# A change to a kernel

A Trainium2 kernel in raw Bass. Each change is traced through the code before it is run; then its result is given, and at the end why.

## The inputs

From the reference program:

~~~python
D_MODEL = 1024
BATCH = 1
SEQ = 512
DEPTH = 2
GRID_W = 64
N_FOURIER_GROUPS = 4
FOURIER_GROUP_DIM = 128
D_FOURIER = N_FOURIER_GROUPS * FOURIER_GROUP_DIM
N_Q_HEADS = 8
N_KV_HEADS = 2
HEAD_DIM = 64
D_ATTN = N_Q_HEADS * HEAD_DIM
D_KV = N_KV_HEADS * HEAD_DIM
ROPE_AXIS_DIM = HEAD_DIM // 2
ROPE_THETA = 10000.0
Q_BLOCK = 128
D_GATE = D_MODEL
SPLITS = [D_FOURIER,
          D_FOURIER + D_ATTN,
          D_FOURIER + D_ATTN + D_KV,
          D_FOURIER + D_ATTN + 2 * D_KV,
          D_FOURIER + D_ATTN + 2 * D_KV + D_GATE]
D_IN_PROJ = D_FOURIER + D_ATTN + 2 * D_KV + 2 * D_GATE
PEER_HEADS = 8
PEER_N_KEYS = 128
PEER_N_EXPERTS = PEER_N_KEYS * PEER_N_KEYS
PEER_TOPK = 16
PEER_QUERY_DIM = 256
PEER_HALF = PEER_QUERY_DIM // 2
PEER_TOKEN_BLOCK = 128
DEEPNORM_ALPHA = (2.0 * DEPTH) ** 0.25
DEEPNORM_BETA = (8.0 * DEPTH) ** -0.25
LN_EPS = 1e-5
RMS_EPS = 1e-6
kernel_name = "hybrid_fnet_gqa_peer_deepnorm_encoder"
_drawn_inputs = setup_inputs
def setup_inputs(seed: int = 0) -> dict:
    key = jax.random.key(seed)
    ks = jax.random.split(key, 20)
    nrm = jax.random.normal
    f32 = jnp.float32
    x = nrm(ks[0], (BATCH, SEQ, D_MODEL), f32)
    ln0_g = 1.0 + 0.02 * nrm(ks[1], (D_MODEL,), f32)
    ln0_b = 0.02 * nrm(ks[2], (D_MODEL,), f32)
    w_in = nrm(ks[3], (DEPTH, D_MODEL, D_IN_PROJ), f32) * D_MODEL ** -0.5
    b_gate = 0.01 * nrm(ks[4], (DEPTH, 2, D_MODEL), f32)
    q_norm_g = 1.0 + 0.02 * nrm(ks[5], (DEPTH, HEAD_DIM), f32)
    k_norm_g = 1.0 + 0.02 * nrm(ks[6], (DEPTH, HEAD_DIM), f32)
    w_branch_fourier = nrm(ks[7], (DEPTH, D_FOURIER, D_MODEL), f32) * D_FOURIER ** -0.5
    w_branch_attn = nrm(ks[8], (DEPTH, D_ATTN, D_MODEL), f32) * D_ATTN ** -0.5
    w_out = nrm(ks[9], (DEPTH, D_MODEL, D_MODEL), f32) * (DEEPNORM_BETA * D_MODEL ** -0.5)
    ln1_g = 1.0 + 0.02 * nrm(ks[10], (DEPTH, D_MODEL), f32)
    ln1_b = 0.02 * nrm(ks[11], (DEPTH, D_MODEL), f32)
    peer_w_query = nrm(ks[12], (DEPTH, D_MODEL, PEER_HEADS * PEER_QUERY_DIM), f32) * D_MODEL ** -0.5
    peer_sub_keys = nrm(ks[13], (DEPTH, PEER_HEADS, 2, PEER_N_KEYS, PEER_HALF), f32) * PEER_HALF ** -0.5
    peer_u = nrm(ks[14], (DEPTH, PEER_N_EXPERTS, D_MODEL), f32) * D_MODEL ** -0.5
    peer_v = nrm(ks[15], (DEPTH, PEER_N_EXPERTS, D_MODEL), f32) * (DEEPNORM_BETA * PEER_HEADS ** -0.5)
    ln2_g = 1.0 + 0.02 * nrm(ks[16], (DEPTH, D_MODEL), f32)
    ln2_b = 0.02 * nrm(ks[17], (DEPTH, D_MODEL), f32)
    return {"x": x, "ln0_g": ln0_g, "ln0_b": ln0_b, "w_in": w_in, "b_gate": b_gate,
            "q_norm_g": q_norm_g, "k_norm_g": k_norm_g,
            "w_branch_fourier": w_branch_fourier, "w_branch_attn": w_branch_attn,
            "w_out": w_out, "ln1_g": ln1_g, "ln1_b": ln1_b,
            "peer_w_query": peer_w_query, "peer_sub_keys": peer_sub_keys,
            "peer_u": peer_u, "peer_v": peer_v, "ln2_g": ln2_g, "ln2_b": ln2_b}
def setup_inputs(seed=0):
    import zlib
    import numpy as np
    out = dict(_drawn_inputs(seed))
    spreads = {}
    factors = {'b_gate': 8.0, 'q_norm_g': 8.0, 'k_norm_g': 8.0}
    for name, (base, spread) in spreads.items():
        noise = np.random.default_rng([zlib.crc32(name.encode()), seed]).standard_normal(out[name].shape)
        drawn = base * np.exp(spread * noise) if base else spread * noise
        out[name] = __import__('jax').numpy.asarray(drawn.astype(out[name].dtype))
    for name, factor in factors.items():
        out[name] = (out[name] * factor).astype(out[name].dtype)
    return out
~~~

## The kernel

This version passes the check below. Parts that the changes do not touch are left out, as marked.

~~~python
from contextlib import ExitStack
import concourse.bass as bass
from concourse import mybir
F32 = mybir.dt.float32
F32R = mybir.dt.float32r
F16 = mybir.dt.float16
U32 = mybir.dt.uint32
ALU = mybir.AluOpType
ACT = mybir.ActivationFunctionType
AX_X = mybir.AxisListType.X
P = 128
S, D, DEPTH = 512, 1024, 2
TB, KD = S // P, D // P
# ... lines 14 to 16 left out
NORMED = HEADS + KV_HEADS
QKV = (HEADS + 2 * KV_HEADS) * HD
RH, KEYS, TOPK = 8, 128, 16
ALPHA = (2.0 * DEPTH) ** 0.25
LN_EPS, RMS_EPS = 1e-5, 1e-6
SCALE = float(HD) ** -0.5
LOWEST = -3.0e38
GATE_SCALE = 2.0 ** 15
# ... lines 25 to 30 left out
P_Q, P_XF, P_KV, P_DFT = 0, 2, 4, 5
P_GF, P_WF, P_GA, P_WA, P_OUT = 6, 10, 12, 16, 18
P_QUERY, P_TAB = 22, 30
NP = P_TAB + 4 * NG
EG = 14
E_BEFORE = 12
# ... lines 37 to 66 left out
C_IDENT, C_IOTA, C_DFT, C_COS, C_SIN = 0, 128, 256, 512, 768
N_CONST = 1024
class Tally:
    def __init__(self, sem, pre, per):
        self.sem, self.pre, self.per = sem, pre, per
    def at(self, layer, n):
        return self.pre + layer * self.per + n
class Chain:
    def __init__(self, eng, sem, base):
        self.eng, self.sem, self.base, self.n = eng, sem, base, 0
    def mark(self, ins):
        self.n += 1
        ins.then_inc(self.sem, 1)
        return self.n
    def wait(self, n=None):
        self.eng.wait_ge(self.sem, self.base + (self.n if n is None else n))
# ... lines 83 to 85 left out
def build(nc, x, stream, keys, ln0, ln1, ln2, qk_gain, gate_bias, consts, out):
    ctx = ExitStack()
    with ctx:
        def sb(name, shape, dt=F32):
            return ctx.enter_context(nc.sbuf_tensor(name, shape, dt))
        def sem(name):
            return ctx.enter_context(nc.semaphore(name))
        def tally(name, pre, per):
            return Tally(sem(name), pre, per)
        X = sb("X", [P, TB, D])
        XTh = sb("XTh", [P, KD, S], F32R)
        XTl = sb("XTl", [P, KD, S], F32R)
# ... lines 98 to 100 left out
        C = sb("C", [P, N_CONST])
        LNP = sb("LNP", [P, 2, D])
        QKG = sb("QKG", [P, 2, HD])
        GB = sb("GB", [P, 2, KD])
        stats = sb("stats", [P, TB, 2, 6])
        mv = sb("mv", [P, TB, 2])
        rs = sb("rs", [P, 4, TB * NORMED])
# ... lines 108 to 193 left out
        Wh = [overlay(f"Wh{i}", kib, [P, CG, S], F32R) for i, kib in enumerate((16, 0))]
        Wl = [overlay(f"Wl{i}", kib, [P, CG, S], F32R) for i, kib in enumerate((32, 8))]
        gate = [overlay(f"gate{i}", kib, [P, S, CG]) for i, kib in enumerate((80, 56))]
        acts_in = [overlay(f"acts_in{i}", 72 - 8 * i, [P, CG, S]) for i in range(2)]
        bank = [ctx.enter_context(nc.psum_tensor(f"bank{i}", [P, S], F32)) for i in range(8)]
        early_acts = nc.dram_tensor("early_acts", [EG * CG, P, S], F32, kind="Internal").ap()
        dense = nc.dram_tensor("dense_gates", [NG, P, S, CG], F32, kind="Internal").ap()
        landed = [sem(f"landed{i}") for i in range(LANDINGS)]
        high_part = tally("high_part", 0, 2 * (NS - A_PIECES - 2 * SG))
        high_within = tally("high_within", 0, 2 * A_PIECES)
# ... lines 204 to 209 stand in the diff
        key_in = tally("key_in", 0, 16)
        x_normed = tally("x_normed", TB, 2 * TB)
        xt_bank = tally("xt_bank", TB, 4 * TB)
        xt_high = tally("xt_high", TB, 4 * TB)
        xt_low = tally("xt_low", TB, 4 * TB)
        root_in = tally("root_in", 2, 6)
        root_out = tally("root_out", 2, 6)
# ... lines 217 to 296 left out
        gate_tail = tally("gate_tail", 0, 2)
        acc_zero = tally("acc_zero", 0, 1)
# ... lines 299 to 306 stand in the diff
        went_on = sem("went_on")
        FILL = [("gf", m) for m in range(KD)] + [("wf", m) for m in range(KD)] + [("ga", m) for m in range(KD)]
# ... lines 309 to 348 left out
        TURN_LOW, TURN_HIGH = [0, 1, 2, 3], [4, 5, 6, 7]
        TURN_WITHIN = {(1, 1): 2, (0, 2): 3}
# ... lines 351 to 354 left out
        def _(sp):
            flat = stream.rearrange("l n p w -> (l n) p w")
            for s in range(LANDINGS):
# ... lines 358 to 367 stand in the diff
                        sp.wait_ge(split.sem, r * (2 * LANDINGS) + 2 * (s - LANDINGS + 1 + ahead))
                        sp.dma_start(landing[s][:], flat[r * LANDINGS + s]).then_inc(landed[s], 16)
            def wide_rows(l, n):
                quarters = flat[l * NP + P_OUT + 2 * n:l * NP + P_OUT + 2 * n + 2]
                for s in range(LANDINGS):
                    sp.wait_ge(split.sem, split.at(l, 2 * (P_OUT + 2 * n + s - LANDINGS + 1)))
                    sp.dma_start(landing[s][:].rearrange("p (c w) -> p c w", c=2),
                                 quarters[:, :, s * PIECE // 2:(s + 1) * PIECE // 2].rearrange("c p w -> p c w")
                                 ).then_inc(landed[s], 16)
            def seven_pieces(l):
                def up_piece(k, s):
                    n = S_FIRST + 2 * k + s
                    sp.wait_ge(split.sem, split.at(l, 2 * (n - LANDINGS + 1)))
                    sp.dma_start(landing[s][:], flat[4 * k + (l * NP + P_UV + 4 + 2 * s)]).then_inc(landed[s], 16)
                def down_piece(k, s):
                    sp.dma_start(vraw[s][:].rearrange("p c w -> p (c w)"),
                                 flat[4 * k + (l * NP + P_UV + 5 + 2 * s)]).then_inc(v_landed[s].sem, 16)
                def plain_piece(n, s, piece):
                    sp.wait_ge(split.sem, split.at(l, 2 * (n + s - LANDINGS + 1)))
                    sp.dma_start(landing[s][:], flat[l * NP + piece]).then_inc(landed[s], 16)
# ... lines 388 to 391 left out
                for s in range(2):
                    sp.wait_ge(spilled[s].sem, spilled[s].at(l, 16 * (S // 64)))
                sp.wait_ge(gate_tail.sem, gate_tail.at(l, 2))
                for s in range(2):
                    down_piece(0, s)
                with sp.Fori(0, SG - 1) as k:
                    up_piece(k + 1, 0)
                    up_piece(k + 1, 1)
                    sp.wait_ge(v_low.sem, v_low.at(l, 7 * k + (P4 + 1)))
                    down_piece(k + 1, 0)
                    sp.wait_ge(v_low.sem, v_low.at(l, 7 * k + 7))
# ... lines 403 to 408 left out
            for l in range(DEPTH):
# ... lines 410 to 412 left out
                    wide_rows(l, n)
                rounds((l * NP + P_OUT + 4) // LANDINGS, (l * NP + P_VA) // LANDINGS, fewer)
# ... lines 415 to 427 stand in the diff
                return x[:, h * PIECE // 2:(h + 1) * PIECE // 2]
            def by_chunks(x, h):
                return x[:].rearrange("p (c h w) -> p h c w", c=2, h=2)[:, h]
# ... lines 431 to 437 stand in the diff
                    pool.sem_inc(went_on, 1)
                    for h in range(2):
                        if sevens is not None:
                            pool.wait_ge(seven_done.sem, seven_done.at(l, sevens[s][h]))
# ... lines 442 to 447 stand in the diff
                for s in range(LANDINGS):
                    pool.wait_ge(landed[s], 16)
# ... lines 450 to 455 stand in the diff
                    pool.sem_inc(went_on, 1)
                    for h in range(2):
                        pool.wait_ge(high_within.sem, high_within.at(l, r * (2 * LANDINGS) + (2 * s + h + 1 - 2 * A_FIRST)))
                        low_half(s, h)
            def seven_lows(l, k):
# ... lines 461 to 464 left out
                def down_low(i):
                    pool.wait_ge(v_high.sem, v_high.at(l, 7 * k + (i + 1)))
                    nc.gpsimd.tensor_tensor(unit(part_l, i), block_of(*UNIT_BLOCK[i]), unit(part_h, i).bitcast(F32),
                                            ALU.subtract).then_inc(v_low.sem, 1)
                def table_sum(n, lows, out, left, right):
# ... lines 470 to 472 left out
                    nc.gpsimd.tensor_tensor(block_of(*out), block_of(*left), block_of(*right),
                                            ALU.subtract).then_inc(t_added.sem, 1)
                b11, b12, b21, b22 = (0, 0), (0, 1), (1, 0), (1, 1)
                pool.sem_inc(went_on, 1)
# ... lines 477 to 489 left out
            def pieces_of(l):
                with pool.Fori(1, P_OUT // LANDINGS) as r:
                    split_round(l, r, 0)
                for n in range(2):
                    split_round(l, P_OUT // LANDINGS + n, 0, by_chunks)
                for s in range(LANDINGS):
                    for h in range(2):
                        pool.sem_inc(went_on, 1)
                        pool.wait_ge(high_part.sem, high_part.at(l, 2 * (P_QUERY + s) + h + 1))
                        low_half(s, h)
                with pool.Fori(P_QUERY // LANDINGS + 1, A_FIRST // LANDINGS) as r:
                    split_round(l, r, 0)
# ... lines 502 to 505 left out
                split_round(l, S_DOWN // LANDINGS, A_PIECES + 2 * SG, in_two,
                            [[7 * SG - 7 + (P4 + 1), 7 * SG - 7 + (P7 + 1)], [7 * SG, 7 * SG]])
                with pool.Fori(S_DOWN // LANDINGS + 1, NS // LANDINGS) as r:
                    split_round(l, r, A_PIECES + 2 * SG)
# ... lines 510 to 520 stand in the diff
                act.wait_ge(root_in.sem, count)
                nc.scalar.activation(rs[:, 1, cols], rs[:, 0, cols], ACT.Sqrt).then_inc(root_out.sem, 1)
            def xt_parts(tbs, banks, at, order=by_block):
                for i, (tb, h) in enumerate(order(tbs)):
                    act.wait_ge(xt_bank.sem, at(i + 1))
                    nc.scalar.copy(XTh[:, 4 * h:4 * h + 4, tb * P:(tb + 1) * P],
# ... lines 527 to 542 stand in the diff
                act.dma_start(LNP[:], ln1[l].partition_broadcast(P)).then_inc(ln_in.sem, 16)
                act.dma_start(QKG[:], qk_gain[l].partition_broadcast(P)).then_inc(par_in.sem, 16)
                act.dma_start(GB[:], gate_bias[l]).then_inc(par_in.sem, 16)
                for tb in range(TB):
                    act.wait_ge(used.sem, used.at(l, P_Q + 2))
                    nc.scalar.copy(qkv[:, tb, 0:S], bank[tb][:]).then_inc(q_copied.sem, 1)
                root(root_in.at(l, 1), slice(0, TB * HEADS))
                for c in range(GROUPS):
                    act.wait_ge(used.sem, used.at(l, P_XF + c // 2 + 1))
                    nc.scalar.copy(xfT[:, c, :], bank[XF_BANK[c]][:]).then_inc(xf_copied.sem, 1)
                for h in range(2):
                    act.wait_ge(used.sem, used.at(l, P_KV + 1))
                    nc.scalar.copy(qkv[:, 2 * h:2 * h + 2, S:QKV],
# ... lines 556 to 563 left out
                for g in range(GROUPS):
# ... lines 565 to 571 left out
                    nc.scalar.copy(sines[:, g, :], bank[SIN_BANK[g]][:, 0:HALF]).then_inc(sines_copied.sem, 1)
                def fill_gates(u):
                    for i, (kind, m) in enumerate(FILL):
# ... lines 575 to 577 left out
                        dst, w, done = (Gf, 0, gatef) if kind == "gf" else (Ga, 1, gatea)
                        nc.scalar.activation(dst[:, m, :], bank[6 + i % 2][:], ACT.Sigmoid,
                                             bias=GB[:, w, m:m + 1]).then_inc(done.sem, 1)
                def stack_copy(i):
                    act.wait_ge(qk_turned.sem, qk_turned.at(l, i + 1))
                    dst = stacked(i)
                    nc.scalar.copy(dst, bank[i % 6][0:dst.shape[0], :]).then_inc(qk_copied.sem, 1)
# ... lines 585 to 611 left out
                for u in range(32):
# ... lines 613 to 615 left out
                    nc.scalar.activation(prob[:, u % 2, :], bank[u % 2][:], ACT.Exp, bias=att[:, 1, u:u + 1],
                                         scale=SCALE, accum_out=att[:, 2, u:u + 1]).then_inc(exped.sem, 1)
# ... lines 618 to 698 left out
                for tb in range(TB):
                    act.wait_ge(route_turned.sem, route_turned.at(l, tb + 1))
                    ts = slice(tb * P, (tb + 1) * P)
# ... lines 702 to 704 left out
                    nc.scalar.activation(wth[:, ts], bank[4 + tb][:, 2 * P:3 * P], ACT.Copy,
                                         scale=GATE_SCALE).then_inc(w_split.sem, 1)
                early_piece(E_BEFORE - 1, 0, True)
                high_ahead(0, E_BEFORE + 1)
                def gate_block(b):
                    for k in range(2):
                        act.wait_ge(spilled[k].sem, spilled[k].at(l, 16 * b))
                        for q in range(8):
                            act.wait_ge(gated.sem, gated.at(l, 16 * b + (8 * k + q + 1)))
                            dst = spill[:, k, :, 4 * q:4 * q + 4, :].rearrange("p g t j -> p t g j")
# ... lines 715 to 724 left out
                def early_half(b, c):
                    slot = (2 * E_BEFORE + c) % 4
                    piece = E_BEFORE + c // 2
# ... lines 728 to 783 left out
                def seven_group(k, par, last):
                    def multiplied(n):
                        return seven_done.sem, seven_done.at(l, 7 * k + n)
                    def added(n):
# ... lines 788 to 850 left out
                for par in range(2):
                    down_highs(EG - 2 + par, par, (used.sem, used.at(l, S_DOWN + 2 * (EG - 2 + par))), None)
# ... lines 853 to 862 stand in the diff
            def inv_root(ch, n_out, cols):
                v, r0 = rs[:, 2, cols], rs[:, 1, cols]
                a, r = rs[:, 0, cols], rs[:, 3, cols]
                nc.vector.reciprocal(a, v).then_inc(root_in.sem, 1)
                dve.wait_ge(root_out.sem, n_out)
                ch.link(nc.vector.scalar_tensor_tensor(out=a, in0=v, scalar=-0.5, in1=r0, op0=ALU.mult, op1=ALU.mult))
                ch.link(nc.vector.tensor_tensor(a, a, r0, ALU.mult))
# ... lines 870 to 876 stand in the diff
                    ch.mark(nc.vector.bn_aggr(mv[:, tb, :], stats[:, tb, :, :].rearrange("p a b -> p (a b)")))
# ... lines 878 to 909 stand in the diff
                for i, (tb, h) in enumerate(order(tbs)):
                    dve.wait_ge(xt_high.sem, at(i + 1))
                    part = XTh[:, 4 * h:4 * h + 4, tb * P:(tb + 1) * P].bitcast(F32)
                    nc.vector.tensor_tensor(XTl[:, 4 * h:4 * h + 4, tb * P:(tb + 1) * P],
                                            bank[banks[i]][:].rearrange("p (k t) -> p k t", k=4),
                                            part, ALU.subtract).then_inc(xt_low.sem, 1)
            pre = Chain(dve, dve_step, 0)
            for pair in range(2):
                for tb in (2 * pair, 2 * pair + 1):
# ... lines 919 to 927 stand in the diff
            with dve.Fori(0, DEPTH) as l:
                dve.sem_clear(dve_step)
                ch = Chain(dve, dve_step, 0)
                def gained(w):
                    g4 = QKG[:, w, :].rearrange("p (r c d) -> p r c d", r=2, c=2)
                    cos_g, sin_g = tables[:, w, 0, :, :], tables[:, w, 1, :, :]
                    ch.mark(nc.vector.tensor_tensor(cos_g, cos, QKG[:, w, :].unsqueeze(1).broadcast_to([P, TB, HD]),
                                                    ALU.mult))
                    for c in range(2):
                        half = [x.rearrange("p t (r c d) -> p t r c d", r=2, c=2)[:, :, :, c, :] for x in (sin_g, sin)]
                        ch.mark(nc.vector.tensor_tensor(
                            half[0], half[1], g4[:, :, 1 - c, :].unsqueeze(1).broadcast_to([P, TB, 2, HD // 4]), ALU.mult))
                def norm_heads(a, b, first, turn, n_root):
# ... lines 941 to 1038 left out
                for u in range(32):
# ... lines 1040 to 1045 left out
                    nc.vector.tensor_scalar(prob[:, u % 2, :], prob[:, u % 2, :], attr[:, u:u + 1], None,
                                            ALU.mult).then_inc(prob_ready.sem, 1)
                    if u in Y_UNITS:
                        g = Y_UNITS.index(u)
                        dve.wait_ge(y_high.sem, y_high.at(l, g + 1))
                        nc.vector.tensor_tensor(yTl[:, g, :], yf[:, g, :], yTh[:, g, :].bitcast(F32),
                                                ALU.subtract).then_inc(y_low.sem, 1)
# ... lines 1053 to 1056 left out
                def mixed_rest(m):
                    dve.wait_ge(mixed_high.sem, mixed_high.at(l, m + 1))
                    nc.vector.tensor_tensor(XTl[:, m, :], bank[m % 4][:], XTh[:, m, :].bitcast(F32),
                                            ALU.subtract).then_inc(mixed_low.sem, 1)
                dve.wait_ge(yf_gated.sem, yf_gated.at(l, KD))
                for m in range(KD):
# ... lines 1063 to 1065 left out
                    nc.vector.tensor_tensor(mix, mix, Ga[:, m, :], ALU.mult).then_inc(ya_gated.sem, 1)
                    dve.wait_ge(ya_gated.sem, ya_gated.at(l, m + 1))
                    nc.vector.tensor_tensor(mix, mix, Gf[:, m, :], ALU.add).then_inc(mixed.sem, 1)
# ... lines 1069 to 1071 left out
                for tb in range(TB):
                    dve.wait_ge(*first_ready(l, tb))
                    xs = X[:, tb, 0:S]
                    nc.vector.scalar_tensor_tensor(out=xs, in0=xs, scalar=ALPHA, in1=bank[4 + tb][:],
                                                   op0=ALU.mult, op1=ALU.add).then_inc(resid.sem, 1)
                    dve.wait_ge(resid.sem, resid.at(l, tb + 1))
                    half_stats(ch, tb, 0)
                for pair in range(2):
                    for tb in (2 * pair, 2 * pair + 1):
                        dve.wait_ge(*rows_ready(l, 0, tb, P_OUT + 4))
                        xs = X[:, tb, S:D]
                        nc.vector.scalar_tensor_tensor(out=xs, in0=xs, scalar=ALPHA, in1=bank[tb][:],
# ... lines 1084 to 1090 stand in the diff
                    n0 = ch.n
                    for half in (0, 8):
                        for tb in range(TB):
                            ch.wait(ch.n - (TB - 1) if ch.n - n0 >= TB else n0)
                            ch.mark(nc.vector.max(vals(tb)[:, half:half + 8], scores(tb)))
                        for tb in range(TB):
                            ch.wait(ch.n - (TB - 1))
                            ch.mark(nc.vector.max_index(idx(tb)[:, half:half + 8], vals(tb)[:, half:half + 8],
                                                        scores(tb)))
                        if half == 0:
                            for tb in range(TB):
                                ch.wait(ch.n - (TB - 1))
                                ch.mark(nc.vector.match_replace(scores(tb), vals(tb)[:, 0:8], scores(tb), LOWEST))
                for h in range(RH):
                    dve.wait_ge(ks_copied.sem, ks_copied.at(l, h + 1))
                    dve.sem_inc(went_on, 1)
# ... lines 1107 to 1109 left out
                    ch.wait()
                    for n in (1, 2, 3, 4, 0):
                        rows, wide = (1 << n if n < 4 else 1), TOPK >> n
# ... lines 1113 to 1120 left out
                    ch.wait()
                    dve.sem_inc(went_on, 1)
                    dve.wait_ge(head_cut.sem, head_cut.at(l, h + 1))
                    dve.sem_inc(went_on, 1)
                    best(LEVELS[-1] + 1, lambda tb: cand[:, tb, :], lambda tb: sv[:, tb, h, :],
                         lambda tb: pos[:, tb, h, :])
                ch.wait()
                s3 = sv[:].rearrange("p t h k -> p (t h) k")
                ch.link(nc.vector.tensor_copy(gsum[:, 0, :].unsqueeze(2), s3[:, :, 0:1]))
                nc.vector.tensor_tensor(s3, s3, gsum[:, 0, :].unsqueeze(2).broadcast_to([P, TB * RH, TOPK]),
                                        ALU.subtract).then_inc(sv_shifted.sem, 1)
# ... lines 1132 to 1167 left out
                for tb in range(TB):
                    dve.wait_ge(route_copied.sem, route_copied.at(l, tb + 1))
                    dve.wait_ge(w_split.sem, w_split.at(l, tb + 1))
                    ts = slice(tb * P, (tb + 1) * P)
# ... lines 1172 to 1317 left out
                def gather_seven(group, half, step):
                    dst, j = [(x12, 0), (x21, 0), (x12, 1), (x21, 1), (x22, 0), (x22, 1)][2 * step + half]
                    dve.wait_ge(seven_added.sem, seven_added.at(l, 7 * SG))
                    dve.wait_ge(y_added.sem, y_added.at(l, 4 * group + (2 * half + 1)))
                    nc.vector.tensor_tensor(dst[:, j, :], dst[:, j, :], acc[:, j, :], ALU.add).then_inc(acc_step.sem, 1)
# ... lines 1323 to 1344 left out
                def last_half(tb, h):
# ... lines 1346 to 1351 left out
                    rows = bank[2 * tb + h][:]
                    nc.vector.tensor_tensor(rows, X[:, tb, h * S:(h + 1) * S], rows, ALU.add).then_inc(y_resid.sem, 1)
# ... lines 1354 to 1359 left out
                        last_stats(tb, h, 2 * h + tb + 1)
                norm_root(ch, 0, root_out.at(l, 5), ln_in.at(l, 32))
                steps = ch.n
                with dve.If_lt(dve.to_reg(l), DEPTH - 1):
# ... lines 1364 to 1370 stand in the diff
                for tb in (2, 3):
                    with dve.If_lt(dve.to_reg(l), DEPTH - 1):
                        low_parts([tb - 2], TURN_LOW[2 * tb - 4:2 * tb - 2], lambda n: xt_high.at(l, 3 * TB + 2 * tb - 4 + n))
# ... lines 1374 to 1387 stand in the diff
                nc.tensor.matmul(dst, sth, mvh, start=first, stop=False)
                nc.tensor.matmul(dst, sth, mvl, start=False, stop=False)
                return nc.tensor.matmul(dst, stl, mvh, start=False, stop=last)
            def turn_x(tbs, banks, normed, low=None, order=by_block):
                for i, (tb, h) in enumerate(order(tbs)):
                    if h == 0:
                        pe.wait_ge(x_normed.sem, normed(tb + 1))
                    if low is not None:
                        pe.wait_ge(xt_low.sem, low(i))
                    for k in range(4):
                        c = 4 * h + k
                        ins = nc.tensor.transpose(bank[banks[i]][:, k * P:(k + 1) * P],
# ... lines 1400 to 1406 stand in the diff
                    pe.wait_ge(split.sem, split.at(l, 2 * n + (half + 1)))
                    return part_h[slot], part_l[slot]
                def columns(n, banks, kc, movh, movl):
                    for c, b in enumerate(banks):
                        if c % (len(banks) // 2) == 0:
                            ph, pl = piece(n, n % 2, c // (len(banks) // 2))
                        for k in range(kc):
                            w = slice((c * kc + k) * P, (c * kc + k + 1) * P)
# ... lines 1415 to 1434 stand in the diff
                    columns(P_XF + n, [bank[XF_BANK[2 * n]], bank[XF_BANK[2 * n + 1]]], KD, XTh, XTl)
                for tb in range(TB):
                    pe.wait_ge(q_copied.sem, q_copied.at(l, tb // 2 + 1))
                    for k in range(KD):
                        if k % (KD // 2) == 0:
                            ph, pl = piece(P_KV, P_KV % 2, k // (KD // 2))
                        ts, w = slice(tb * P, (tb + 1) * P), slice(k * 256, (k + 1) * 256)
# ... lines 1442 to 1447 stand in the diff
                                           dft[:, 0:P], start=True, stop=True)
                ins.then_inc(chan_done.sem, 1)
                pe.wait_ge(q_copied.sem, q_copied.at(l, TB))
# ... lines 1451 to 1458 left out
                ph, pl = piece(P_DFT, P_DFT % 2, 1)
# ... lines 1460 to 1497 left out
                def filler():
                    n = P_GF
                    for i, (kind, m) in enumerate(FILL):
# ... lines 1501 to 1507 left out
                        if m % (per // 2) == 0:
                            ph, pl = piece(n, n % 2, m % per // (per // 2))
# ... lines 1510 to 1564 left out
                for m in range(KD):
                    n = P_WA + m // 4
                    if m % 2 == 0:
                        ph, pl = piece(n, n % 2, m % 4 // 2)
# ... lines 1569 to 1575 left out
                def out_rows(dst, n, tb, midway=None):
                    ph, pl = piece(P_OUT + n, (P_OUT + n) % 2)
                    ph, pl = [x[:].rearrange("p (c k w) -> p c k w", c=2, k=4) for x in (ph, pl)]
                    for k in range(4):
# ... lines 1580 to 1583 left out
                        kk = n % 2 * 4 + k
                        if n < 2 and tb == 0:
                            pe.wait_ge(mixed_low.sem, mixed_low.at(l, kk + 1))
                        ts = slice(tb * P, (tb + 1) * P)
# ... lines 1588 to 1607 left out
                for pair in range(2):
                    if pair == 1:
                        turn_x([3], [6, 7], lambda n: x_normed.at(l, n), lambda i: xt_low.at(l, TB + i + 3))
                    for h in range(2):
                        if pair == 0 and h == 1:
                            pe.wait_ge(resid.sem, resid.at(l, 4 + TB))
                        ts = slice(pair * 2 * P, (pair + 1) * 2 * P)
                        for f in range(2):
                            ph, pl = piece(P_QUERY + h, (P_QUERY + h) % 2, f)
# ... lines 1617 to 1673 left out
                def dense_gates(b, first):
                    for q in range(16):
# ... lines 1676 to 1679 left out
                        for t in range(4):
                            dst = bank[4 + q % 4][:, t * P:(t + 1) * P]
# ... lines 1682 to 1694 left out
                def up(half, n, slot, bank_free):
                    for c in (2 * half, 2 * half + 1):
                        ph, pl = piece(n, slot, c % 2)
# ... lines 1698 to 1703 left out
                def weighed_rows(dst, wh, wl, n, slot, tb, before_last=None):
                    ph, pl = piece(n, slot)
                    for c in range(CG):
# ... lines 1707 to 1710 left out
                        ts, w = slice(tb * P, (tb + 1) * P), slice(c * S, (c + 1) * S)
# ... lines 1712 to 1726 left out
                def seven_products(k, par, i):
# ... lines 1728 to 1730 left out
                    for j in range(2):
                        ts = slice(j * P, (j + 1) * P)
# ... lines 1733 to 1784 left out
def shape_tables():
# ... lines 1786 to 1801 left out
    scale = 1.0 / np.sqrt(float(S * P))
    pos_dft = np.zeros((P, PIECE))
    for a in range(2):
        rows = b[a * P:(a + 1) * P]
# ... lines 1806 to 1817 left out
    consts, pos_dft = shape_tables()
# ... lines 1819 to 1865 left out
~~~

## The check

Each version is built for the chip and then run in the instruction-level simulator with its race detector on. The run must end, and the outputs must be finite and agree with the reference within bounds. A version can fail by a data race, a semaphore race, a deadlock, NaN or inf, wrong values, a read of memory that it has not written, or a refusal by the build. The simulator fills memory that was never written with NaN and refuses most reads of bytes that still belong to an earlier tile.

## Change 1, to the kernel above

~~~diff
--- before.py
+++ after.py
@@ -204,6 +204,8 @@
         split = tally("split", 0, 2 * NS)
         used = tally("used", 0, NS)
         x_in = [sem(f"x_in{tb}") for tb in range(TB)]
+        gains_in = sem("gains_in")
+        ident_in = sem("ident_in")
         const_in = sem("const_in")
         ln_in = tally("ln_in", 16, 32)
         par_in = tally("par_in", 0, 32)
@@ -299,8 +301,11 @@
         acc_step = tally("acc_step", 0, 6)
         first_halves = tally("first_halves", 0, 3)
         y_resid = tally("y_resid", 0, 2 * TB)
+        x_banked = sem("x_banked")
+        rooted = tally("rooted", 1, 1)
         x_centred = sem("x_centred")
         x_scaled = sem("x_scaled")
+        x_last = sem("x_last")
         x_out = sem("x_out")
         out_done = sem("out_done")
         dve_step = sem("dve_step")
@@ -358,10 +363,11 @@
                 for tb in (2 * s, 2 * s + 1):
                     sp.dma_start(X[:, tb, :], x[tb * P:(tb + 1) * P]).then_inc(x_in[tb], 16)
                 if s == 0:
-                    sp.dma_start(LNP[:], ln0.partition_broadcast(P)).then_inc(ln_in.sem, 16)
+                    sp.dma_start(LNP[:, 0:1], ln0[0:1].partition_broadcast(P)).then_inc(gains_in, 16)
+                    sp.dma_start(C[:, 0:C_IOTA], consts[:, 0:C_IOTA]).then_inc(ident_in, 16)
+                    sp.dma_start(LNP[:, 1:2], ln0[1:2].partition_broadcast(P)).then_inc(ln_in.sem, 16)
                 sp.dma_start(landing[s][:], flat[s]).then_inc(landed[s], 16)
-                if s == 0:
-                    sp.dma_start(C[:], consts).then_inc(const_in, 16)
+            sp.dma_start(C[:, C_IOTA:], consts[:, C_IOTA:]).then_inc(const_in, 16)
             def rounds(first, end, ahead):
                 with sp.Fori(first, end) as r:
                     for s in range(LANDINGS):
@@ -415,13 +421,13 @@
                 seven_pieces(l)
                 rounds((l * NP + P_VA) // LANDINGS, (l * NP + P_UV) // LANDINGS, fewer + (S_DOWN + 4 - P_VA))
                 begin = (l + 1) * NP // LANDINGS
-            for tb in range(TB):
-                if tb < TB - 1:
-                    sp.wait_ge(x_out, tb + 1)
-                else:
-                    sp.wait_ge(x_normed.sem, x_normed.at(DEPTH - 1, TB + 1))
+            for tb, added in enumerate((1, 2, 4)):
+                sp.wait_ge(x_out, added)
                 sp.dma_start(out[tb * P:(tb + 1) * P], X[:, tb, :]).then_inc(out_done, 16)
-            sp.wait_ge(out_done, 16 * TB)
+            sp.wait_ge(x_last, 1)
+            sp.dma_start(out[3 * P:4 * P, 0:S], X[:, 3, 0:S]).then_inc(out_done, 16)
+            sp.wait_ge(out_done, 16 * (TB + 1))
+        TAIL_ROWS = [(0, slice(0, D)), (1, slice(0, D)), (2, slice(0, S)), (2, slice(S, D))]
         @block.gpsimd
         def _(pool):
             def in_two(x, h):
@@ -431,7 +437,7 @@
             def low_half(s, h, halves=in_two):
                 nc.gpsimd.tensor_tensor(halves(part_l[s], h), halves(landing[s], h), halves(part_h[s], h).bitcast(F32),
                                         ALU.subtract).then_inc(split.sem, 1)
-            def split_round(l, r, skipped, halves=in_two, sevens=None):
+            def split_round(l, r, skipped, halves=in_two, sevens=None, last_after=None):
                 for s in range(LANDINGS):
                     pool.wait_ge(landed[s], l * (8 * NS) + (r * 16 + 16))
                     pool.wait_ge(used.sem, used.at(l, r * LANDINGS + (s - SPLITS + 1)))
@@ -442,6 +448,8 @@
                         nc.gpsimd.tensor_scalar(halves(part_h[s], h), halves(landing[s], h), 1.0, 0.0, ALU.mult,
                                                 ALU.add).then_inc(high_part.sem, 1)
                         pool.wait_ge(high_part.sem, high_part.at(l, r * (2 * LANDINGS) + (2 * (s - skipped) + h + 1)))
+                        if (s, h) == (1, 1) and last_after is not None:
+                            pool.wait_ge(rooted.sem, last_after)
                         low_half(s, h, halves)
             def first_round():
                 pool.wait_ge(x_normed.sem, 2)
@@ -450,6 +458,8 @@
                     pool.sem_inc(went_on, 1)
                     for h in range(2):
                         pool.wait_ge(high_part.sem, 2 * s + h + 1)
+                        if (s, h) == (1, 1):
+                            pool.wait_ge(rooted.sem, 1)
                         low_half(s, h)
             def low_round(l, r):
                 for s in range(LANDINGS):
@@ -510,11 +520,11 @@
             first_round()
             pieces_of(0)
             with pool.Fori(1, DEPTH) as l:
-                split_round(l, 0, 0)
+                split_round(l, 0, 0, last_after=rooted.at(l, 0))
                 pieces_of(l)
-            for tb in range(TB - 1):
-                pool.wait_ge(x_scaled, tb + 1)
-                nc.gpsimd.tensor_tensor(X[:, tb, :], X[:, tb, :], LNP[:, 1, :], ALU.add).then_inc(x_out, 1)
+            for n, (tb, w) in enumerate(TAIL_ROWS):
+                pool.wait_ge(x_scaled, n + 1)
+                nc.gpsimd.tensor_tensor(X[:, tb, w], X[:, tb, w], LNP[:, 1, w], ALU.add).then_inc(x_out, 1)
         @block.scalar
         def _(act):
             def root(count, cols):
@@ -527,16 +537,25 @@
                                    bank[banks[i]][:].rearrange("p (k t) -> p k t", k=4)).then_inc(xt_high.sem, 1)
             for k in range(2):
                 act.sem_inc(spilled[k].sem, 16)
+            def scaled_rows(tb, w, n_centred):
+                act.wait_ge(x_centred, n_centred)
+                nc.scalar.activation(X[:, tb, w], X[:, tb, w], ACT.Copy, scale=rs[:, 3, tb:tb + 1]).then_inc(x_scaled, 1)
             def first_highs(s):
                 act.wait_ge(landed[s], 16)
                 for h in range(2):
                     w = slice(h * PIECE // 2, (h + 1) * PIECE // 2)
                     nc.scalar.copy(part_h[s][:, w], landing[s][:, w]).then_inc(high_part.sem, 1)
+            def row_to_banks(tb):
+                act.wait_ge(x_in[tb], 16)
+                for h in range(2):
+                    nc.scalar.copy(bank[2 * tb + h][:], X[:, tb, h * S:(h + 1) * S]).then_inc(x_banked, 1)
             root(1, slice(0, 2))
             first_highs(0)
             xt_parts([0, 1], TURN_LOW, lambda n: n)
             first_highs(1)
+            row_to_banks(2)
             root(2, slice(2, 4))
+            row_to_banks(3)
             with act.Fori(0, DEPTH) as l:
                 xt_parts([2, 3], TURN_HIGH, lambda n: xt_bank.at(l, n))
                 act.wait_ge(x_normed.sem, x_normed.at(l, 0))
@@ -853,10 +872,14 @@
                 root(root_in.at(l, 5), slice(0, 2))
                 with act.If_lt(act.to_reg(l), DEPTH - 1):
                     xt_parts([0, 1], TURN_LOW, lambda n: xt_bank.at(l, 3 * TB + n))
+                with act.If_eq(act.to_reg(l), DEPTH - 1):
+                    for tb in range(2):
+                        scaled_rows(tb, slice(0, D), 2 * tb + 2)
                 root(root_in.at(l, 6), slice(2, 4))
-            for tb in range(TB - 1):
-                act.wait_ge(x_centred, tb + 1)
-                nc.scalar.activation(X[:, tb, :], X[:, tb, :], ACT.Copy, scale=rs[:, 3, tb:tb + 1]).then_inc(x_scaled, 1)
+            for h in range(2):
+                scaled_rows(2, slice(h * S, (h + 1) * S), 4 + h + 1)
+            act.wait_ge(x_last, 2)
+            act.dma_start(out[3 * P:4 * P, S:D], X[:, 3, S:D]).then_inc(out_done, 16)
         @block.vector
         def _(dve):
             dve.sem_inc(seven_added.sem, 7)
@@ -870,7 +893,7 @@
                 ch.link(nc.vector.scalar_tensor_tensor(out=r, in0=a, scalar=1.5, in1=r0, op0=ALU.add, op1=ALU.mult))
             def half_stats(ch, tb, h, rows=None):
                 ch.mark(nc.vector.bn_stats(stats[:, tb, h, :], X[:, tb, h * S:(h + 1) * S] if rows is None else rows))
-            def norm_root(ch, pair, n_root, n_par):
+            def norm_root(ch, pair, n_root, n_par=None):
                 ch.wait()
                 cols = slice(2 * pair, 2 * pair + 2)
                 for tb in (2 * pair, 2 * pair + 1):
@@ -878,32 +901,42 @@
                 ch.wait()
                 ch.link(nc.vector.tensor_scalar(rs[:, 2, cols], mv[:, cols, 1], LN_EPS, None, ALU.add))
                 inv_root(ch, n_root, cols)
-                dve.wait_ge(ln_in.sem, n_par)
-                dve.sem_inc(went_on, 1)
-            def centred(ch, tb, to_x):
-                halves = [(bank[2 * tb + h][:], slice(h * S, (h + 1) * S)) for h in range(2)]
-                for rows, w in halves:
-                    ch.mark(nc.vector.scalar_tensor_tensor(out=X[:, tb, w] if to_x else rows, in0=rows,
-                                                           scalar=mv[:, tb, 0:1], in1=LNP[:, 0, w],
-                                                           op0=ALU.subtract, op1=ALU.mult))
-                ch.wait()
-                return halves
+                if n_par is not None:
+                    dve.wait_ge(ln_in.sem, n_par)
+                    dve.sem_inc(went_on, 1)
+            def banks_of(tb):
+                return [(bank[2 * tb + h][:], slice(h * S, (h + 1) * S)) for h in range(2)]
+            def centre(dst, rows, tb, w):
+                return nc.vector.scalar_tensor_tensor(out=dst, in0=rows, scalar=mv[:, tb, 0:1], in1=LNP[:, 0, w],
+                                                      op0=ALU.subtract, op1=ALU.mult)
+            def scale_and_shift(rows, tb, w):
+                return nc.vector.scalar_tensor_tensor(out=X[:, tb, w], in0=rows, scalar=rs[:, 3, tb:tb + 1],
+                                                      in1=LNP[:, 1, w], op0=ALU.mult, op1=ALU.add)
             def normed_banks(ch, tbs):
                 for tb in tbs:
-                    for rows, w in centred(ch, tb, False):
-                        ins = nc.vector.scalar_tensor_tensor(out=X[:, tb, w], in0=rows, scalar=rs[:, 3, tb:tb + 1],
-                                                             in1=LNP[:, 1, w], op0=ALU.mult, op1=ALU.add)
+                    for rows, w in banks_of(tb):
+                        ch.mark(centre(rows, rows, tb, w))
+                    ch.wait()
+                    for rows, w in banks_of(tb):
+                        ins = scale_and_shift(rows, tb, w)
                     ins.then_inc(x_normed.sem, 1)
-            def centred_rows(ch, tbs):
+            def centred_rows(tbs):
                 for tb in tbs:
-                    centred(ch, tb, True)
-                    dve.sem_inc(x_centred, 1)
-            def layer_norm(ch, pair, n_root, n_par):
-                norm_root(ch, pair, n_root, n_par)
-                for tb in (2 * pair, 2 * pair + 1):
+                    for rows, w in banks_of(tb):
+                        centre(X[:, tb, w], rows, tb, w).then_inc(x_centred, 1)
+            def last_rows(ch, tb):
+                for rows, w in banks_of(tb):
+                    ch.mark(centre(rows, rows, tb, w))
+                ch.wait()
+                for rows, w in banks_of(tb):
+                    scale_and_shift(rows, tb, w).then_inc(x_last, 1)
+            def normed_rows(ch, tbs, bias_in=None):
+                for tb in tbs:
                     xb = X[:, tb, :]
                     ch.link(nc.vector.scalar_tensor_tensor(out=xb, in0=xb, scalar=mv[:, tb, 0:1], in1=LNP[:, 0, :],
                                                            op0=ALU.subtract, op1=ALU.mult))
+                    if bias_in is not None:
+                        dve.wait_ge(ln_in.sem, bias_in)
                     nc.vector.scalar_tensor_tensor(out=xb, in0=xb, scalar=rs[:, 3, tb:tb + 1], in1=LNP[:, 1, :],
                                                    op0=ALU.mult, op1=ALU.add).then_inc(x_normed.sem, 1)
             def low_parts(tbs, banks, at, order=by_block):
@@ -919,9 +952,15 @@
                     dve.wait_ge(x_in[tb], 16)
                     half_stats(pre, tb, 0)
                     half_stats(pre, tb, 1)
-                layer_norm(pre, pair, pair + 1, 16)
+                norm_root(pre, pair, pair + 1)
                 if pair == 0:
+                    dve.wait_ge(gains_in, 16)
+                    normed_rows(pre, (0, 1), 16)
                     low_parts([0, 1], TURN_LOW, lambda n: n)
+            dve.sem_inc(rooted.sem, 1)
+            for tb in (2, 3):
+                dve.wait_ge(x_banked, 2 * (tb - 1))
+                normed_banks(pre, (tb,))
             low_parts([2, 3], TURN_HIGH, lambda n: xt_high.at(0, n))
             dve.wait_ge(const_in, 16)
             pre.link(nc.vector.tensor_copy(iota2[:], iota.unsqueeze(2).broadcast_to([P, KEYS, 2])))
@@ -1084,7 +1123,8 @@
                                                        op0=ALU.mult, op1=ALU.add).then_inc(resid.sem, 1)
                         dve.wait_ge(resid.sem, resid.at(l, 4 + tb + 1))
                         half_stats(ch, tb, 1)
-                    layer_norm(ch, pair, root_out.at(l, 3 + pair), ln_in.at(l, 16))
+                    norm_root(ch, pair, root_out.at(l, 3 + pair), ln_in.at(l, 16))
+                    normed_rows(ch, (2 * pair, 2 * pair + 1))
                     low_parts([2 * pair, 2 * pair + 1], [4, 5, 6, 7], lambda n: xt_high.at(l, TB + TB * pair + n),
                               by_half if pair == 0 else by_block)
                 def best(width, scores, vals, idx):
@@ -1364,7 +1404,7 @@
                     normed_banks(ch, (0, 1))
                 ch.n = steps
                 with dve.If_eq(dve.to_reg(l), DEPTH - 1):
-                    centred_rows(ch, (0, 1))
+                    centred_rows((0, 1))
                 for tb in (2, 3):
                     last_half(tb, 0)
                     last_stats(tb, 0, tb + 3)
@@ -1374,14 +1414,15 @@
                     last_half(tb, 1)
                     last_stats(tb, 1, tb + 5)
                 norm_root(ch, 1, root_out.at(l, 6), ln_in.at(l, 32))
+                dve.sem_inc(rooted.sem, 1)
                 steps = ch.n
                 with dve.If_lt(dve.to_reg(l), DEPTH - 1):
                     normed_banks(ch, (2, 3))
                     low_parts([2, 3], TURN_HIGH, lambda n: xt_high.at(l, 4 * TB + n))
                 ch.n = steps
                 with dve.If_eq(dve.to_reg(l), DEPTH - 1):
-                    centred_rows(ch, (2,))
-                    normed_banks(ch, (3,))
+                    centred_rows((2,))
+                    last_rows(ch, 3)
         @block.tensor
         def _(pe):
             def product(dst, sth, stl, mvh, mvl, first, last):
@@ -1400,7 +1441,7 @@
                                                   X[:, tb, c * P:(c + 1) * P], ident)
                     ins.then_inc(xt_bank.sem, 1)
             pe.sem_inc(seven_done.sem, 1)
-            pe.wait_ge(const_in, 16)
+            pe.wait_ge(ident_in, 16)
             turn_x([0, 1], TURN_LOW, lambda n: n)
             with pe.Fori(0, DEPTH) as l:
                 def piece(n, slot, half=0):
@@ -1415,20 +1456,24 @@
                             ins = product(b[:], ph[:, w], pl[:, w], movh[:, k, :], movl[:, k, :],
                                           k == 0, k == kc - 1)
                     ins.then_inc(used.sem, 1)
-                for pair in range(2):
+                def by_rows(a):
+                    return [(tb, k) for tb in (a, a + 1) for k in range(4)]
+                def by_piece_halves(a):
+                    return [(tb, 2 * h + k) for h in range(2) for tb in (a, a + 1) for k in range(2)]
+                for pair, steps in enumerate((by_piece_halves(0), by_rows(2))):
                     for n in range(2):
                         ph, pl = piece(P_Q + n, (P_Q + n) % 2)
-                        for tb in (2 * pair, 2 * pair + 1):
-                            pe.wait_ge(xt_low.sem, xt_low.at(l, 2 * tb + 1 + n - TB))
-                            for k in range(4):
-                                if k == 2:
-                                    piece(P_Q + n, (P_Q + n) % 2, 1)
-                                if k == 2 and (n, tb) in TURN_WITHIN:
-                                    rows = TURN_WITHIN[n, tb]
-                                    turn_x([rows], TURN_HIGH[2 * rows - 4:2 * rows - 2], lambda m: x_normed.at(l, m - TB))
-                                kk, ts, w = 4 * n + k, slice(tb * P, (tb + 1) * P), slice(k * S, (k + 1) * S)
-                                ins = product(bank[tb][:], XTh[:, kk, ts], XTl[:, kk, ts], ph[:, w], pl[:, w],
-                                              kk == 0, kk == KD - 1)
+                        for tb, k in steps:
+                            if k == 0:
+                                pe.wait_ge(xt_low.sem, xt_low.at(l, 2 * tb + 1 + n - TB))
+                            if k == 2:
+                                piece(P_Q + n, (P_Q + n) % 2, 1)
+                            if k == 2 and (n, tb) in TURN_WITHIN:
+                                rows = TURN_WITHIN[n, tb]
+                                turn_x([rows], TURN_HIGH[2 * rows - 4:2 * rows - 2], lambda m: x_normed.at(l, m - TB))
+                            kk, ts, w = 4 * n + k, slice(tb * P, (tb + 1) * P), slice(k * S, (k + 1) * S)
+                            ins = product(bank[tb][:], XTh[:, kk, ts], XTl[:, kk, ts], ph[:, w], pl[:, w],
+                                          kk == 0, kk == KD - 1)
                         if pair == 1:
                             ins.then_inc(used.sem, 1)
                 for n in range(2):
@@ -1442,6 +1487,7 @@
                         ins = product(bank[tb // 2][:, (tb % 2) * 256:(tb % 2 + 1) * 256], XTh[:, k, ts],
                                       XTl[:, k, ts], ph[:, w], pl[:, w], k == 0, k == KD - 1)
                 ins.then_inc(used.sem, 1)
+                pe.wait_ge(const_in, 16)
                 pe.wait_ge(xf_copied.sem, xf_copied.at(l, GROUPS))
                 for g in range(GROUPS):
                     ins = nc.tensor.matmul(bank[CHAN_BANK[0]][0:1, g * P:(g + 1) * P], xfT[:, g, HALF:HALF + 1],
~~~

### Trace

1. Hunks in order.
- New semaphores `gains_in`, `ident_in`, `x_banked`, `rooted` (pre 1, per 1) and `x_last`.
- The SP prologue splits LNP into rows 0:1 and 1:2, and C into 0:128 and 128:1024.
- The SP tail issues `out` rows 0 to 2 on `x_out` 1, 2, 4 and half of row 3 on `x_last` 1. The `out_done` total becomes 80.
- Pool: `TAIL_ROWS`, and waits on `rooted` before the low half (1,1).
- ACT: `scaled_rows`, `row_to_banks` (banks 4 to 7), `scaled_rows` inside `If_eq`, and an ACT store of the other half of row 3.
- DVE: `norm_root` with optional `n_par`; `centred` and `layer_norm` are removed; `centred_rows` loses its chain; `last_rows` and `normed_rows` are new; rows 2 and 3 of the prologue go through banks.
- PE: waits on `ident_in`, a new step order for pair 0, and a `const_in` wait before the channel matmuls.

2. Prologue loads. `LNP[:, 0:1]` is [P,1,D], the shape of the broadcast of `ln0[0:1]`. DVE waits `gains_in` 16 before row 0 is read, and `ln_in` 16 (`bias_in`) before row 1 is read. `ln_in` still totals 16 here, so its later tally values hold. `ident` is columns 0:128, behind `ident_in`. The first printed PE use of `dft` follows the new `const_in` wait, and DVE keeps its own `const_in` wait before `iota`.

3. Rows through banks. ACT waits `x_in[2]` and writes banks 4 and 5 (`x_banked` 1, 2), then banks 6 and 7 (3, 4). DVE waits `2 * (tb - 1)`, which is 2 for row 2 and 4 for row 3, so its writes to X and to the banks follow ACT's reads and writes. PE is in banks 0 to 3 for the first turns. It takes banks 4 and 5 after `x_normed` 3 and banks 6 and 7 after 4. Could `root(2)` hang? ACT reaches it after `xt_parts([0, 1])`, which needs `x_normed` 1 and 2 and `ident`, and neither depends on it. No cycle.

4. `rooted`. DVE increments once in the prologue and once per layer, giving 1, 2, 3. Pool waits 1 in `first_round`, and at l=1 `rooted.at(1, 0)` = 2, reached at the end of layer 0. That DVE point needs only layer 0 products, not pieces of layer 1. All increments come from one engine.

5. PE order for pair 0: (0,0),(0,1),(1,0),(1,1),(0,2),(0,3),(1,2),(1,3). At l=0 the `xt_low` waits are 1 and 3 for n=0, then 2 and 4 for n=1. Bank 0 was released at 1 and bank 1 at 2, so the start of bank 1 after 3 is clean. The two accumulations sit in different banks, so interleaving them does not clear each other's bits. The turn of row 2 still occurs at (n=1, tb=1, k=2) and that of row 3 at pair 1, n=0.

6. Tail counts. `x_centred` gets 2 per row: rows 0 and 1 end at 2 and 4, and row 2 gives 5 and 6. ACT waits 2, 4, 5, 6. `x_scaled` reaches 4, Pool waits 1 to 4, and `x_out` reaches 4. SP waits 1, 2, 4. `x_last` 1 covers columns 0:S and 2 covers S:D. `out_done` is 3 + 1 + 1 stores at 16 each, which is 80, the awaited value. These agree.

7. Chain accounting around the layer's last norm. `Chain.mark` raises the Python count `n` at build time and emits one increment of `dve_step`; `wait` uses that count. Let `steps` = N after `norm_root(ch, 0, ...)`.
- `If_lt(l, DEPTH - 1)`: `normed_banks(ch, (0, 1))` marks `centre` twice per row, so 4 marks and count N+4.
- `ch.n = steps` resets it to N for the other branch.
- `If_eq`: previously `centred_rows(ch, (0, 1))` also made 4 marks, leaving N+4 whichever branch ran. It is now `centred_rows((0, 1))`, whose `centre(...)` carries `then_inc(x_centred, 1)` and marks nothing.

Does any printed line restore the count? After the `If_eq` come `last_half(tb, 0)`, `last_stats`, an `If_lt` with `low_parts` (no mark) and `last_half(tb, 1)`. None does. The count continues from N.

8. Layer 0 by hand. `If_lt` runs, so `dve_step` really stands at N+4 while the build counts N. The body of `last_stats` is left out, but the `bn_stats` that `norm_root` waits for through `ch.wait()` are chain marks in `half_stats`. With four statistics (two rows, two halves) the count becomes N+4 and the semaphore's final value N+8.

`norm_root(ch, 1, ...)` opens with `ch.wait()`, which waits for N+4. The fourth mark of `normed_banks` already met that, before any of these statistics. `bn_aggr` then reads `stats[:, 2..3]` with no wait on the `bn_stats` that write it. After two `bn_aggr` marks the count is N+6, still short of N+8, so `tensor_scalar` reads `mv` without a wait on `bn_aggr`. The `ch.link` steps of `inv_root` lag by the same four.

9. Does queue order rescue it? The Trainium skill's VectorE page says the pipeline drain does not make a same-engine read-after-write safe, and that without a semaphore a small statistic can be read stale. The `y_resid` wait orders the residual write ahead of `bn_stats`, not `bn_stats` ahead of `bn_aggr`. So the write of `stats` and its read are unordered on every schedule of layer 0.

10. Other effects. The lag makes waits too easy, so it causes no hang. In layer 1 `If_lt` is skipped, the semaphore is N, and count and value agree. The second pair of branches resets `ch.n` in the same way, with the body ending soon after. In layer 0 `normed_banks(ch, (2, 3))` also waits four short, so its in-place bank writes and the following reads are unordered too, later than step 8. All increments come from DVE in order, so the primary fault is unordered data rather than a wait shared between rival increments.

11. Weighing. Loads, banks, PE order and tail counts close. The lost marks in `centred_rows` leave layer 0's chain four behind, and the first access exposed is `bn_aggr` on `stats` for rows 2 and 3. The race detector should report that before any value comparison. Forecast: a data race.

Verdict before the run: it fails with a data race (chance of passing: 5 in 100).

### Result

The version failed with a data race.

~~~text
RaceCondition: Single-core race (core 0)
READ(stats) without proper synchronization with prior op WRITE(stats) which is DVE instruction #2088, but this READ is only synchronized with DVE instructions through #2087.
Prior Instruction I-6386 : DVE BNStats wait:S[y_resid]>=R[DVE_tmp_3546] out=[dt.float32@stats_set+42:[[48, 128], [1, 6]]] in=[dt.float32@bank7_set:[[512, 128], [1, 512]]]  update:S[dve_step]++1
Current Instruction I-6389 : DVE BNStatsAggregate out=[dt.float32@mv_set+6:[[8, 128], [1, 2]]] in=[dt.float32@stats_set+36:[[48, 128], [1, 12]]]  update:S[dve_step]++1
~~~

## Trying a fix

Steps 7 and 8 of the trace found this. `I-6389` is the `bn_aggr` of row 3 (`stats` at +36, `mv` at +6), and `I-6386`, DVE #2088, is the `bn_stats` at +42. Its `y_resid` wait covers the work through #2087. A repair must give both branches four counts of `dve_step`.

~~~diff
--- before.py
+++ after.py
@@ -1403,6 +1403,6 @@
                 with dve.If_lt(dve.to_reg(l), DEPTH - 1):
                     normed_banks(ch, (0, 1))
-                ch.n = steps
                 with dve.If_eq(dve.to_reg(l), DEPTH - 1):
+                    dve.sem_inc(dve_step, ch.n - steps)
                     centred_rows((0, 1))
                 for tb in (2, 3):
~~~

The count now stays at N+4 after both branches. Layer 0 reaches it by the four marks of `normed_banks`, layer 1 by `sem_inc` of 4, so the next `ch.wait()` needs N+8 and covers all four `bn_stats`. The added increment most likely follows a wait for N inside `ch.link`, whose body is left out. The second pair of branches ends the body, where `sem_clear` restarts the chain. A fault hidden in the new tail or prologue remains the main risk. Chance of passing: 82 in 100.

The patched version passed the check.

The pass confirms the unequal counts of step 8 as the fault and agrees with the guess about `ch.link`, whose body stays unseen; the patched version was not run on a chip. The patch cures the fault: the aggregates wait for all the statistics again, and no part of the change is given up. "A repair must give both branches four counts" is too strong: the build count must only match `dve_step` on each path, so moving the marks of both arms to another semaphore would also do. A separate semaphore on the `bn_stats` alone would not, since the chain would stay four short for the reads of `mv`. No other printed place needs mending.

## Why change 1 failed

The rule comes from the code: a `Chain` counts at build time, and where a later wait uses its count, that count must equal what its semaphore holds on whichever branch runs. Before the change both arms made equal marks, which is what made the reset `ch.n = steps` safe.

A chip is likely harmed. The VectorE page says program order does not protect a same-engine read-after-write, though one intervening op removed it, and row 2's aggregate likely intervenes here. But `tensor_scalar` reads `mv` directly after row 3's aggregate, with its wait met early too.

The trace in hindsight. The trace's forecast was right, and steps 7 and 8 decided it.

Step 8 is too wide in "reads `stats[:, 2..3]` with no wait on the `bn_stats` that write it", as is step 11 with "`stats` for rows 2 and 3". The `y_resid` wait before the last BNStats already orders the three earlier ones, so only row 3's second half is exposed. Step 9's "not `bn_stats` ahead of `bn_aggr`" holds for that last one only.

Step 8 rested on the left-out body of `last_stats`; the update of `dve_step` in the message settles it. Step 10's later fault, `normed_banks(ch, (2, 3))` four short, is absent in the patched version. Its pass also settles for the checker the loads, banks, `rooted` and tail counts of steps 2 to 6.

To carry over. When a helper called in one arm of a runtime branch stops marking a build-time chain, compare the count after both arms with the semaphore on each path, including any reset such as `ch.n = steps` that relied on the arms making equal marks. Then find which later reads still have another wait covering them.
